# Gated convolution block, grouped biased attention block, residuals and final normalisation

A Trainium2 kernel in raw Bass, and a series of changes to it. Each change is traced through the code, then its result is given.

The kernel runs on raw engine queues in one block, and semaphores alone order the five queues. SP streams weight slabs into the ring `raw`, ACT and the Pool or DVE queue split each half slab into `w_hi` and `w_lo`, and PE multiplies the parts into `bank[0]` to `bank[3]` of the eight PSUM banks. The first half gates and convolves 16 channel tiles with 31 taps on DVE, and the second half runs 16 heads of three groups each: scores in `bank[2]` to `bank[4]`, softmax in `prob`, values through `bank[5]` and `bank[6]`, the head's result in `bank[7]`. Each stream has counted waits such as `mm_halves` and `lo_halves`, so a slot is refilled only when its last reader has counted. Where ACT and DVE both read a bank that holds two tiles, the waits count tiles in pairs.

## The inputs

The reference program's inputs, by name, type and shape:

~~~text
x: float32 [1, 256, 2048]
a_norm: float32 [1, 2048]
a_w_in: float32 [1, 2048, 6144]
a_conv_w: float32 [1, 31, 2048]
a_conv_b: float32 [1, 2048]
a_ln_g: float32 [1, 2048]
a_ln_b: float32 [1, 2048]
a_w_out: float32 [1, 2048, 2048]
kv_norm: float32 [2048]
w_kv: float32 [2048, 12288]
b_norm: float32 [1, 2048]
b_w_in: float32 [1, 2048, 8192]
b_w_out: float32 [1, 2048, 2048]
rel_bias: float32 [32, 16]
final_norm: float32 [2048]
~~~

## The kernel

This version passes the check below. Parts that the changes do not touch are left out, as marked.

~~~python
import math
from contextlib import ExitStack
import concourse.bass as bass
from concourse import mybir
import numpy as np
F32 = mybir.dt.float32
F32R = mybir.dt.float32r
ALU = mybir.AluOpType
ACT = mybir.ActivationFunctionType
AX = mybir.AxisListType
P = 128
S = 256
D = 2048
KT = D // P
TT = S // P
HEADS = D // P
GROUPS = ((128, 1), (512, 4), (2048, 16))
NG = len(GROUPS)
TAPS = 31
BUCKETS = 32
MAX_DISTANCE = 2048
EPS = 1e-6
MASKED = -1e30
SCALE = float(P) ** -0.5
SLAB = 2048
HALF = SLAB // 2
CHUNK = 512
CHUNKS = D // CHUNK
RKT = 4
BIAS_W = 2 * S
ROW_CONV_B, ROW_LN_G, ROW_LN_B, ROW_A_NORM, ROW_KV_NORM, ROW_B_NORM = range(TAPS, TAPS + 6)
ROWS = TAPS + 6
class Stream:
    def __init__(self, base, count, per_turn, ring, half_ring, lo_base):
        self.base, self.count, self.per_turn = base, count, per_turn
        self.ring, self.half_ring, self.lo_base = ring, half_ring, lo_base
    def slot(self, j):
        return RAW_SLOTS - self.ring + j % self.ring
    def half_slot(self, half):
        return HALF_SLOTS - self.half_ring + half % self.half_ring
    def slabs_before(self, turn):
        return self.base + turn * self.per_turn
    def mm_halves(self, turn, half):
        return 2 * self.base + turn * (2 * self.per_turn) + (half + 1)
    def lo_halves(self, turn, half):
        return self.lo_base + turn * (2 * self.per_turn) + (half + 1)
RAW_SLOTS, HALF_SLOTS = 5, 6
CONV = Stream(0, 3 * KT, 3, 3, 6, 0)
A_OUT = Stream(3 * KT, CHUNKS * KT // RKT, KT // RKT, 4, 4, 6 * KT)
QKV = Stream(A_OUT.base + A_OUT.count, HEADS * (3 * NG + 1), 3 * NG + 1, 5, 5, 0)
B_OUT = Stream(QKV.base + QKV.count, A_OUT.count, A_OUT.per_turn, 4, 4, A_OUT.lo_base + 2 * A_OUT.count)
def fills(stream, slot):
    n = 0
    for s in (CONV, A_OUT, QKV, B_OUT):
        if s is stream:
            return n
        if slot >= RAW_SLOTS - s.ring:
            n += s.count // s.ring
def positive(eng, sem, value):
    if not isinstance(value, int) or value > 0:
        eng.wait_ge(sem, value)
def build(nc, x, a_norm, a_w_in, a_conv_w, a_conv_b, a_ln_g, a_ln_b, a_w_out, kv_norm, w_kv, b_norm,
          b_w_in, b_w_out, rel_bias, final_norm, bucket_rows, out):
    ctx = ExitStack()
    with ctx:
        def sb(name, shape, dt=F32):
            return ctx.enter_context(nc.sbuf_tensor(name, shape, dt))
        def shared(*tensors):
            with ExitStack() as early:
                return [early.enter_context(nc.sbuf_tensor(n, s, d)) for n, s, d in tensors]
        def sem(name):
            return ctx.enter_context(nc.semaphore(name))
# ... lines 73 to 104 left out
        bank = [ctx.enter_context(nc.psum_tensor(f"bank{i}", [P, 512], F32)) for i in range(8)]
# ... lines 106 to 108 left out
        bias_dram = nc.dram_tensor("bias_dram", [HEADS, NG * BIAS_W], F32, kind="Internal")
        resid_dram = nc.dram_tensor("resid_dram", [P, TT, D], F32, kind="Internal")
# ... lines 111 to 123 left out
        mean_ready, centered, squared, var_part = sem("mean_ready"), sem("centered"), sem("squared"), sem("var_part")
        ln_std_ready, ln_rstd_ready = sem("ln_std_ready"), sem("ln_rstd_ready")
        ln_scaled, swished, y_ready, y_hi, y_lo = (
            sem("ln_scaled"), sem("swished"), sem("y_ready"), sem("y_hi"), sem("y_lo"))
        x1_added, x1_squared, x1_summed, resid_stored = (
            sem("x1_added"), sem("x1_squared"), sem("x1_summed"), sem("resid_stored"))
        x1_std, x1_rstd, x1_normed, x1_turned = sem("x1_std"), sem("x1_rstd"), sem("x1_normed"), sem("x1_turned")
        kv_hi, kv_lo, qb_hi, qb_lo = sem("kv_hi"), sem("kv_lo"), sem("qb_hi"), sem("qb_lo")
        bias_loaded, bias_added, max_ready, exp_done = (
            sem("bias_loaded"), sem("bias_added"), sem("max_ready"), sem("exp_done"))
        scores_done, v_turned, v_copied = sem("scores_done"), sem("v_turned"), sem("v_copied")
        z_tanh_ready, z_gate_ready = sem("z_tanh_ready"), sem("z_gate_ready")
        row_maxed, rden_ready, prob_ready, prob_turned, prob_copied = (
            sem("row_maxed"), sem("rden_ready"), sem("prob_ready"), sem("prob_turned"), sem("prob_copied"))
        attended, y2_ready, y2_hi, y2_lo = sem("attended"), sem("y2_ready"), sem("y2_hi"), sem("y2_lo")
        resid_in, gain_in = sem("resid_in"), sem("gain_in")
        x2_added, x2_squared, x2_summed, x2_std, x2_rstd = (
            sem("x2_added"), sem("x2_squared"), sem("x2_summed"), sem("x2_std"), sem("x2_rstd"))
        out_ready, out_stored = sem("out_ready"), sem("out_stored")
        sq_sum = stat[:, 0:2]
        std = stat[:, 2:4]
        rstd = stat[:, 4:6]
        sq_part = stat[:, 6:14].rearrange("p (t c) -> p t c", t=TT)
        row_max = stat[:, 14:16]
        neg_max = stat[:, 16:18]
        den = stat[:, 18:20]
        rden = stat[:, 20:22]
        scrap = stat[:, 22:23]
        def load_slab(sp, stream, turn, j, src):
            slot = stream.slot(j)
            if isinstance(turn, int) and turn == 0 and j < stream.ring:
                before = {id(CONV): None, id(A_OUT): CONV, id(QKV): A_OUT, id(B_OUT): QKV}[id(stream)]
                if before is not None:
                    last = 2 * (before.count + j - stream.ring + 1)
                    sp.wait_ge(lo_dve if before is QKV else lo_pool, before.lo_base + last)
            else:
                sp.wait_ge(lo_dve if stream is QKV else lo_pool,
                           stream.lo_halves(turn, 2 * (j - stream.ring) + 1))
            sp.dma_start(raw[:, slot, :], src).then_inc(raw_in[slot], 16)
        def split_hi(act, stream, turn, j):
            slot = stream.slot(j)
            loads = fills(stream, slot) + j // stream.ring + 1
            for half in (2 * j, 2 * j + 1):
                part = (half % 2) * HALF
                if half % 2 == 0:
                    act.wait_ge(raw_in[slot], 16 * (turn * (stream.per_turn // stream.ring) + loads))
                positive(act, mm_done, stream.mm_halves(turn, half - stream.half_ring))
                nc.scalar.activation(w_hi[:, stream.half_slot(half), :], raw[:, slot, part:part + HALF],
                                     ACT.Copy).then_inc(hi_done, 1)
        def split_lo(eng, stream, turn, j, done):
            slot = stream.slot(j)
            for half in (2 * j, 2 * j + 1):
                part = (half % 2) * HALF
                eng.wait_ge(hi_done, stream.mm_halves(turn, half))
                eng.tensor_tensor(w_lo[:, stream.half_slot(half), :], raw[:, slot, part:part + HALF],
                                  w_hi[:, stream.half_slot(half), :].bitcast(F32),
                                  ALU.subtract).then_inc(done, 1)
        def project(pe, stream, turn, j, dst, source, source_ready=None):
            for half in (2 * j, 2 * j + 1):
                slot = stream.half_slot(half)
                pe.wait_ge(lo_dve if stream is QKV else lo_pool, stream.lo_halves(turn, half))
                for k in range(KT // 2):
                    kt = (half % 2) * (KT // 2) + k
# ... lines 187 to 212 left out
        def out_slab(w, c, q):
            return w.rearrange("(kt p) n -> p kt n", p=P)[:, q * RKT:(q + 1) * RKT, c * CHUNK:(c + 1) * CHUNK]
        def head_slab(j, first_col):
            if j < 2 * NG:
                v, g = divmod(j, NG)
                return kv_cols[:, :, bass.ds(first_col + (2 * g + v) * D, P)]
            return q_cols[:, :, bass.ds(first_col + (j - 2 * NG) * D, P)]
        block = ctx.enter_context(nc.Block())
        @block.sync
        def _(sp):
            x_rows = x.rearrange("b (t p) d -> p (b t) d", p=P)
            for t in range(TT):
                sp.dma_start(x_sb[:, t, :], x_rows[:, t, :]).then_inc(x_in[t], 16)
            for j in range(3):
                load_slab(sp, CONV, 0, j, w_in_cols[:, :, j * D:j * D + P])
            with sp.Fori(1, KT) as c:
                cols = [sp.snap(c * P + j * D) for j in range(3)]
                for j in range(3):
                    load_slab(sp, CONV, c, j, w_in_cols[:, :, bass.ds(cols[j], P)])
            sp.wait_ge(vec_copied, NG)
            sp.dma_start(bias_dram.ap(), bias_vec).then_inc(vec_stored, 16)
            sp.wait_ge(vec_stored, 16)
            for c in range(CHUNKS):
                for q in range(A_OUT.per_turn):
                    load_slab(sp, A_OUT, c, q, out_slab(a_w_out[0], c, q))
            def load_bias(first):
                src = bass.AP(bias_dram, first, [[1, P], [BIAS_W, NG], [1, S]])
                sp.dma_start(bias[:, :, :], src).then_inc(bias_loaded, 16)
            for j in range(QKV.per_turn):
                load_slab(sp, QKV, 0, j, head_slab(j, 0))
                if j == 1:
                    sp.wait_ge(x1_turned, TT * KT)
                    sp.dma_start(resid_dram.ap(), x_sb[:, :, :]).then_inc(resid_stored, 16)
            load_bias(P)
            with sp.Fori(1, HEADS) as h:
                col = sp.snap(h * P)
                cols = [sp.snap(col + (2 * (j % NG) + j // NG) * D) if j < 2 * NG
                        else sp.snap(col + (j - 2 * NG) * D) for j in range(QKV.per_turn)]
                first = sp.snap(h * (NG * BIAS_W) + P)
                for j in range(QKV.per_turn):
                    w = kv_cols if j < 2 * NG else q_cols
                    load_slab(sp, QKV, h, j, w[:, :, bass.ds(cols[j], P)])
                sp.wait_ge(bias_added, 3 * h)
                load_bias(first)
            for c in range(CHUNKS):
                for q in range(B_OUT.per_turn):
                    load_slab(sp, B_OUT, c, q, out_slab(b_w_out[0], c, q))
                    if (c, q) == (0, 1):
                        sp.wait_ge(mm_done, QKV.mm_halves(HEADS - 1, 2 * QKV.per_turn - 1))
                        sp.wait_ge(resid_stored, 16)
                        sp.dma_start(resid[:, :, :], resid_dram.ap()).then_inc(resid_in, 16)
                        sp.dma_start(gain_row[:, :], final_norm.rearrange("(a n) -> a n", a=1)
                                     .partition_broadcast(P)[:, 0, :]).then_inc(gain_in, 16)
            out_rows = out.rearrange("b (t p) d -> p (b t) d", p=P)
            for t in range(TT):
                sp.wait_ge(out_ready, t + 1)
                sp.dma_start(out_rows[:, t, :], resid[:, t, :]).then_inc(out_stored, 16)
            sp.wait_ge(out_stored, 16 * TT)
        @block.gpsimd
        def _(pool):
            nc.gpsimd.memset(raw[BUCKETS:BUCKETS + 1, 0, NG * BIAS_W:NG * BIAS_W + HEADS],
                             MASKED).then_inc(rel_mask, 1)
            pool.wait_ge(rel_mask, 1)
            nc.gpsimd.memset(ident[:, :], 0.0).then_inc(consts, 1)
            nc.gpsimd.memset(mean_w[:, :], 1.0 / D).then_inc(consts, 1)
            pool.wait_ge(consts, 2)
            nc.gpsimd.affine_select(out=ident[:, :], in_=ident[:, :], compare_op=ALU.not_equal, fill=1.0,
                                    base=0, pattern=[[-1, P]], channel_multiplier=1).then_inc(consts, 1)
            with pool.Fori(0, KT) as c:
                for j in range(3):
                    split_lo(pool, CONV, c, j, lo_pool)
            with pool.Fori(0, CHUNKS) as c:
                for q in range(A_OUT.per_turn):
                    split_lo(pool, A_OUT, c, q, lo_pool)
            with pool.Fori(0, CHUNKS) as c:
                for q in range(B_OUT.per_turn):
                    split_lo(pool, B_OUT, c, q, lo_pool)
        @block.scalar
        def _(act):
# ... lines 292 to 295 left out
            act.dma_start(buckets, bucket_rows).then_inc(bias_in, 16)
            act.dma_start(rel[0:BUCKETS, :], rel_bias).then_inc(bias_in, 16)
            for t in range(TT):
                act.wait_ge(x_in[t], 16)
# ... lines 300 to 304 left out
            act.wait_ge(std_ready, 1)
            nc.scalar.activation(scrap, std[:, 0:1], ACT.Sigmoid).then_inc(std_ready, 1)
            split_hi(act, CONV, 0, 0)
            split_hi(act, CONV, 0, 1)
            act.wait_ge(param_ready, 2)
            for kt in range(KT):
                act.wait_ge(x_turned, 2 * TT * (kt // 2 + 1))
                nc.scalar.activation(act_a[:, kt, 0, :], bank[kt // 2][:, (kt % 2) * S:(kt % 2 + 1) * S],
                                     ACT.Copy, scale=param[:, kt, ROW_A_NORM:ROW_A_NORM + 1]).then_inc(in_hi, 1)
            def copy_upper(c, j):
                act.wait_ge(mm_done, CONV.mm_halves(c, 2 * j + 1))
                positive(act, summed, 3 * c + (j - 2 if j == 0 else 0))
                nc.scalar.activation(upper[:, j, :], bank[j][:, S:2 * S], ACT.Copy).then_inc(upper_copied, 1)
            def gate_b(c):
                act.wait_ge(summed, 3 * c + 2)
                positive(act, u_ready, c)
                nc.scalar.activation(b_sig[:, :], b_sum[:, :], ACT.Sigmoid).then_inc(b_gated, 1)
            def gate_z(c):
                act.wait_ge(summed, 3 * c + 3)
                positive(act, gate_ready, c)
                nc.scalar.activation(z_sig[:, :], z_sum[:, :], ACT.Sigmoid).then_inc(z_gated, 1)
            split_hi(act, CONV, 0, 2)
            copy_upper(0, 0)
            with act.Fori(1, KT) as c:
                split_hi(act, CONV, c, 0)
                copy_upper(c - 1, 1)
                split_hi(act, CONV, c, 1)
                gate_b(c - 1)
                copy_upper(c - 1, 2)
                split_hi(act, CONV, c, 2)
                gate_z(c - 1)
                copy_upper(c, 0)
# ... lines 337 to 358 left out
            def square_chunk(buf, c, added, done):
                for t in range(TT):
                    act.wait_ge(added, TT * c + t + 1)
                    nc.scalar.activation(xn[:, t, c * CHUNK:(c + 1) * CHUNK], buf[:, t, c * CHUNK:(c + 1) * CHUNK],
                                         ACT.Square, accum_out=sq_part[:, t, c:c + 1]).then_inc(done, 1)
            for n in range(2, A_OUT.count):
                c, q = divmod(n, A_OUT.per_turn)
                split_hi(act, A_OUT, c, q)
                if q == 2 and c > 0:
                    square_chunk(x_sb, c - 1, x1_added, x1_squared)
            split_hi(act, QKV, 0, 0)
            split_hi(act, QKV, 0, 1)
            square_chunk(x_sb, CHUNKS - 1, x1_added, x1_squared)
            act.wait_ge(x1_summed, 1)
            nc.scalar.activation(std, sq_sum, ACT.Sqrt, bias=stat[:, 23:24], scale=1.0 / D).then_inc(x1_std, 1)
            act.wait_ge(x1_std, 1)
            nc.scalar.activation(scrap, std[:, 0:1], ACT.Exp, scale=0.0).then_inc(x1_std, 1)
            for kt in range(KT):
                act.wait_ge(x1_turned, 2 * TT * (kt // 2 + 1))
                nc.scalar.activation(act_a[:, kt, 0, ::-1], bank[kt // 2][:, (kt % 2) * S:(kt % 2 + 1) * S],
                                     ACT.Copy, scale=param[:, kt, ROW_KV_NORM:ROW_KV_NORM + 1]).then_inc(kv_hi, 1)
            for kt in range(KT):
                act.wait_ge(kv_lo, 2 * (kt // 2 + 1))
                nc.scalar.activation(act_b[:, kt, 0, :], bank[kt // 2][:, (kt % 2) * S:(kt % 2 + 1) * S],
                                     ACT.Copy, scale=param[:, kt, ROW_B_NORM:ROW_B_NORM + 1]).then_inc(qb_hi, 1)
            def copy_upper_head(h, j):
                act.wait_ge(mm_done, QKV.mm_halves(h, 2 * j + 1))
                positive(act, summed, 3 * KT + h * QKV.per_turn + (j - 1))
                nc.scalar.activation(upper[:, j % 2, :], bank[j % 2][:, S:2 * S], ACT.Copy).then_inc(upper_copied, 1)
            def tanh_gate(h):
                act.wait_ge(summed, 3 * KT + (h + 1) * QKV.per_turn)
                nc.scalar.activation(z_tanh[:, :], z_t[:, :], ACT.Tanh, scale=0.5).then_inc(z_tanh_ready, 1)
            def copy_v(h):
                act.wait_ge(v_turned, h + 1)
                for b, (g0, n) in enumerate(((0, 2), (2, 1))):
                    nc.scalar.activation(v_rows[:, g0:g0 + n, :, :].rearrange("p g t d -> p (g t d)"),
                                         bank[5 + b][:, 0:n * S], ACT.Copy).then_inc(v_copied, 1)
            def exps(h):
                act.wait_ge(max_ready, h + 1)
                nc.scalar.activation(prob[:, 0:NG * P], prob[:, 0:NG * P], ACT.Exp, bias=neg_max[:, 0:1],
                                     accum_out=den[:, 0:1]).then_inc(exp_done, 1)
                nc.scalar.activation(prob[:, NG * P:], prob[:, NG * P:], ACT.Exp, bias=neg_max[:, 1:2],
                                     accum_out=den[:, 1:2]).then_inc(exp_done, 1)
            def copy_probs(h):
                act.wait_ge(prob_turned, h + 1)
                for g in range(NG):
                    nc.scalar.activation(prob_t[:, g, :], bank[2 + g][:, 0:3 * P], ACT.Copy).then_inc(prob_copied, 1)
            for j in range(2, QKV.per_turn):
                split_hi(act, QKV, 0, j)
# ... lines 408 to 422 left out
            last = HEADS - 1
            split_hi(act, B_OUT, 0, 0)
            copy_upper_head(last, QKV.per_turn - 2)
            split_hi(act, B_OUT, 0, 1)
            copy_upper_head(last, QKV.per_turn - 1)
            act.wait_ge(y2_ready, last)
            for kt in range(last):
                nc.scalar.activation(act_a[:, kt, 0, :], y2[:, kt, :], ACT.Copy).then_inc(y2_hi, 1)
            copy_v(last)
            tanh_gate(last)
            exps(last)
            split_hi(act, B_OUT, 0, 2)
            copy_probs(last)
            split_hi(act, B_OUT, 0, 3)
            act.wait_ge(y2_ready, HEADS)
            nc.scalar.activation(act_a[:, last, 0, :], y2[:, last, :], ACT.Copy).then_inc(y2_hi, 1)
            def square_out(c):
                for t in range(TT):
                    act.wait_ge(x2_added, TT * c + t + 1)
                    nc.scalar.activation(y2[:, 8 * t + 2 * c:8 * t + 2 * c + 2, :].rearrange("p k s -> p (k s)"),
                                         resid[:, t, c * CHUNK:(c + 1) * CHUNK], ACT.Square,
                                         accum_out=sq_part[:, t, c:c + 1]).then_inc(x2_squared, 1)
            for n in range(B_OUT.per_turn, B_OUT.count):
                c, q = divmod(n, B_OUT.per_turn)
                split_hi(act, B_OUT, c, q)
                if q == 2 and c > 0:
                    square_out(c - 1)
            square_out(CHUNKS - 1)
            act.wait_ge(x2_summed, 1)
            nc.scalar.activation(std, sq_sum, ACT.Sqrt, bias=stat[:, 23:24], scale=1.0 / D).then_inc(x2_std, 1)
        @block.vector
        def _(dve):
            nc.vector.memset(stat[:, 23:24], EPS).then_inc(eps_set, 1)
            nc.vector.memset(u[:, 0:TAPS - 1], 0.0).then_inc(eps_set, 1)
            dve.wait_ge(std_ready, 1)
            nc.vector.reciprocal(rstd, std).then_inc(rstd_ready, 1)
            dve.wait_ge(rstd_ready, 1)
            for t in range(TT):
                nc.vector.tensor_scalar(xn[:, t, :], x_sb[:, t, :], rstd[:, t:t + 1], None,
                                        ALU.mult).then_inc(x_normed, 1)
            for b in range(2):
                dve.wait_ge(rows_turned, b + 1)
                nc.vector.tensor_copy(param[:, 8 * b:8 * b + 8, :].rearrange("p k r -> p (k r)"),
                                      bank[6 + b][:, 0:8 * ROWS]).then_inc(param_ready, 1)
            for kt in range(KT):
                dve.wait_ge(in_hi, 2 * (kt // 2 + 1))
                if kt == 0:
                    dve.wait_ge(param_ready, 2)
                nc.vector.scalar_tensor_tensor(
                    out=act_a[:, kt, 1, :], in0=bank[kt // 2][:, (kt % 2) * S:(kt % 2 + 1) * S],
                    scalar=param[:, kt, ROW_A_NORM:ROW_A_NORM + 1], in1=act_a[:, kt, 0, :].bitcast(F32),
                    op0=ALU.mult, op1=ALU.subtract).then_inc(in_lo, 1)
            for g in range(NG):
                dve.wait_ge(vec_made, g + 1)
                nc.vector.tensor_copy(bias_vec[:, g * BIAS_W:(g + 1) * BIAS_W], bank[5 + g][0:HEADS, :]
                                      ).then_inc(vec_copied, 1)
            def add_halves(c, j, dst):
                dve.wait_ge(upper_copied, 3 * c + (j + 1))
                nc.vector.tensor_tensor(dst, bank[j][:, 0:S], upper[:, j, :], ALU.add).then_inc(summed, 1)
            def tap(c, k):
                acc = bank[3][:, (k % 2) * S:(k % 2 + 1) * S]
                dve.wait_ge(tap_done, c * (TAPS + 1) + k - 1 if k else c * (TAPS + 1))
                if k == 0:
                    nc.vector.tensor_scalar(acc, u[:, k:k + S], taps[:, k:k + 1], taps[:, TAPS:TAPS + 1],
                                            ALU.mult, ALU.add).then_inc(tap_done, 1)
                elif k == 1:
                    nc.vector.tensor_scalar(acc, u[:, k:k + S], taps[:, k:k + 1], None,
                                            ALU.mult).then_inc(tap_done, 1)
                else:
                    nc.vector.scalar_tensor_tensor(out=odd_taps[:, :] if k == TAPS - 2 else acc,
                                                   in0=u[:, k:k + S], scalar=taps[:, k:k + 1], in1=acc,
                                                   op0=ALU.mult, op1=ALU.add).then_inc(tap_done, 1)
            def join_taps(c, dst):
                dve.wait_ge(tap_done, c * (TAPS + 1) + TAPS)
                nc.vector.tensor_tensor(dst, bank[3][:, 0:S], odd_taps[:, :], ALU.add).then_inc(tap_done, 1)
            def load_taps(c, src):
                dve.wait_ge(u_ready, c + 1)
                nc.vector.tensor_copy(taps[:, :], src).then_inc(taps_copied, 1)
                dve.wait_ge(taps_copied, c + 1)
            def glu(c):
                dve.wait_ge(b_gated, c + 1)
                positive(dve, tap_done, c * (TAPS + 1))
                nc.vector.tensor_tensor(u[:, TAPS - 1:], a_sum[:, :], b_sig[:, :], ALU.mult).then_inc(u_ready, 1)
            def gate_out(c, dst):
                dve.wait_ge(z_gated, c + 1)
                nc.vector.tensor_tensor(dst, z_sum[:, :], z_sig[:, :], ALU.mult).then_inc(gate_ready, 1)
            add_halves(0, 0, a_sum[:, :])
            add_halves(0, 1, b_sum[:, :])
            glu(0)
            add_halves(0, 2, z_sum[:, :])
            with dve.Fori(1, KT) as c:
                tile_before = dve.snap(c - 1)
                dve.wait_ge(u_ready, c)
                add_halves(c, 0, a_sum[:, :])
                gate_out(c - 1, gate[:, bass.ds(tile_before, 1), :].rearrange("p a s -> p (a s)"))
# ... lines 518 to 525 left out
                glu(c)
                dve.wait_ge(gate_ready, c)
                add_halves(c, 2, z_sum[:, :])
            last = KT - 1
# ... lines 530 to 539 left out
            dve.wait_ge(ln_std_ready, 1)
            nc.vector.reciprocal(ln_rstd[:, :], ln_std[:, :]).then_inc(ln_rstd_ready, 1)
            dve.wait_ge(ln_rstd_ready, 1)
            dve.wait_ge(squared, 4)
            dve.wait_ge(gate_ready, KT)
            for kt in range(KT + 2):
                if kt < KT:
# ... lines 547 to 556 left out
            for c in range(CHUNKS):
# ... lines 558 to 560 left out
                for t in range(TT):
                    cols = x_sb[:, t, c * CHUNK:(c + 1) * CHUNK]
                    nc.vector.tensor_tensor(cols, bank[2 * (c % 2) + t][:, :], cols, ALU.add).then_inc(x1_added, 1)
            split_lo(dve, QKV, 0, 1, lo_dve)
            dve.wait_ge(x1_squared, TT * CHUNKS)
            nc.vector.tensor_reduce(sq_sum, sq_part, AX.X, ALU.add).then_inc(x1_summed, 1)
            dve.wait_ge(x1_std, 1)
            nc.vector.reciprocal(rstd, std).then_inc(x1_rstd, 1)
            dve.wait_ge(x1_rstd, 1)
            dve.wait_ge(x1_added, TT * CHUNKS)
            for t in range(TT):
                nc.vector.tensor_scalar(xn[:, t, :], x_sb[:, t, :], rstd[:, t:t + 1], None,
                                        ALU.mult).then_inc(x1_normed, 1)
            for kt in range(KT):
                dve.wait_ge(kv_hi, 2 * (kt // 2 + 1))
                nc.vector.scalar_tensor_tensor(
                    out=act_a[:, kt, 1, ::-1], in0=bank[kt // 2][:, (kt % 2) * S:(kt % 2 + 1) * S],
                    scalar=param[:, kt, ROW_KV_NORM:ROW_KV_NORM + 1], in1=act_a[:, kt, 0, ::-1].bitcast(F32),
                    op0=ALU.mult, op1=ALU.subtract).then_inc(kv_lo, 1)
            for kt in range(KT):
                dve.wait_ge(qb_hi, 2 * (kt // 2 + 1))
                nc.vector.scalar_tensor_tensor(
                    out=act_b[:, kt, 1, :], in0=bank[kt // 2][:, (kt % 2) * S:(kt % 2 + 1) * S],
                    scalar=param[:, kt, ROW_B_NORM:ROW_B_NORM + 1], in1=act_b[:, kt, 0, :].bitcast(F32),
                    op0=ALU.mult, op1=ALU.subtract).then_inc(qb_lo, 1)
            def head_sum(h, j):
                dst = [k_t, v_t, q_t][j // NG][:, j % NG, :] if j < 3 * NG else z_t[:, :]
                dve.wait_ge(upper_copied, 3 * KT + h * QKV.per_turn + (j + 1))
                nc.vector.tensor_tensor(dst, bank[j % 2][:, 0:S], upper[:, j % 2, :], ALU.add).then_inc(summed, 1)
            def biased_scores(h):
                dve.wait_ge(scores_done, h + 1)
                dve.wait_ge(bias_loaded, 16 * (h + 1))
                positive(dve, prob_turned, h)
                nc.vector.scalar_tensor_tensor(
                    out=prob[:, 0:NG * P].rearrange("p (g k) -> p g k", g=NG),
                    in0=bank[2][:, 0:NG * P].rearrange("p (g k) -> p g k", g=NG), scalar=SCALE,
                    in1=bias[:, :, 0:P], op0=ALU.mult, op1=ALU.add).then_inc(bias_added, 1)
                nc.vector.scalar_tensor_tensor(
                    out=prob[:, NG * P:NG * P + 2 * S].rearrange("p (g k) -> p g k", g=2),
                    in0=bank[3][:, 0:2 * S].rearrange("p (g k) -> p g k", g=2), scalar=SCALE,
                    in1=bias[:, 0:2, :], op0=ALU.mult, op1=ALU.add).then_inc(bias_added, 1)
                nc.vector.scalar_tensor_tensor(
                    out=prob[:, NG * P + 2 * S:], in0=bank[4][:, 0:S], scalar=SCALE,
                    in1=bias[:, 2, :], op0=ALU.mult, op1=ALU.add).then_inc(bias_added, 1)
                for t, cols in enumerate((prob[:, 0:NG * P], prob[:, NG * P:])):
                    dve.wait_ge(bias_added, 3 * h + (1 if t == 0 else 3))
                    nc.vector.tensor_reduce(row_max[:, t:t + 1], cols, AX.X, ALU.max).then_inc(row_maxed, 1)
                dve.wait_ge(row_maxed, 2 * (h + 1))
                nc.vector.tensor_scalar(neg_max, row_max, -1.0, None, ALU.mult).then_inc(max_ready, 1)
            def normalise(h):
                dve.wait_ge(exp_done, 2 * (h + 1))
                nc.vector.reciprocal(rden, den).then_inc(rden_ready, 1)
                dve.wait_ge(rden_ready, h + 1)
                for t, cols in enumerate((prob[:, 0:NG * P], prob[:, NG * P:])):
                    nc.vector.tensor_scalar(cols, cols, rden[:, t:t + 1], None, ALU.mult).then_inc(prob_ready, 1)
            def gated(h, dst):
                dve.wait_ge(z_tanh_ready, h + 1)
                nc.vector.scalar_tensor_tensor(out=z_gate[:, :], in0=z_tanh[:, :], scalar=1.0, in1=z_t[:, :],
                                               op0=ALU.add, op1=ALU.mult).then_inc(z_gate_ready, 1)
                dve.wait_ge(z_gate_ready, h + 1)
                dve.wait_ge(attended, h + 1)
                nc.vector.scalar_tensor_tensor(out=dst, in0=bank[7][:, 0:S], scalar=0.5, in1=z_gate[:, :],
                                               op0=ALU.mult, op1=ALU.mult).then_inc(y2_ready, 1)
            for j in range(2, QKV.per_turn):
                split_lo(dve, QKV, 0, j, lo_dve)
                if j == 2:
                    dve.wait_ge(x1_turned, TT * KT)
                head_sum(0, j - 2)
            with dve.Fori(1, HEADS) as h:
# ... lines 630 to 655 left out
            gated(last, y2[:, last, :])
            dve.wait_ge(y2_hi, HEADS)
            nc.vector.tensor_tensor(act_a[:, last, 1, :], y2[:, last, :], act_a[:, last, 0, :].bitcast(F32),
                                    ALU.subtract).then_inc(y2_lo, 1)
            dve.wait_ge(resid_in, 16)
            for c in range(CHUNKS):
                dve.wait_ge(mm_done, B_OUT.mm_halves(c, 2 * B_OUT.per_turn - 1))
                for t in range(TT):
                    cols = resid[:, t, c * CHUNK:(c + 1) * CHUNK]
                    nc.vector.tensor_tensor(cols, bank[2 * (c % 2) + t][:, :], cols, ALU.add).then_inc(x2_added, 1)
            dve.wait_ge(x2_squared, TT * CHUNKS)
            nc.vector.tensor_reduce(sq_sum, sq_part, AX.X, ALU.add).then_inc(x2_summed, 1)
            dve.wait_ge(x2_std, 1)
            nc.vector.reciprocal(rstd, std).then_inc(x2_rstd, 1)
            dve.wait_ge(x2_rstd, 1)
            dve.wait_ge(x2_added, TT * CHUNKS)
# ... lines 672 to 676 left out
        def _(pe):
# ... lines 678 to 685 left out
            def turn_rows(turned, kt):
                for t in range(TT):
                    nc.tensor.transpose(bank[kt // 2][:, (kt % 2) * S + t * P:(kt % 2) * S + (t + 1) * P],
                                        xn[:, t, kt * P:(kt + 1) * P], ident[:, :]).then_inc(turned, 1)
# ... lines 690 to 694 left out
            pe.wait_ge(bias_in, 32)
            pe.wait_ge(rel_mask, 1)
            pe.wait_ge(in_lo, KT)
            for g in range(NG):
# ... lines 699 to 702 left out
            with pe.Fori(1, KT) as c:
                for j in range(3):
                    pe.wait_ge(summed, 3 * c + (j - 2))
                    project(pe, CONV, c, j, bank[j], act_a)
            for kt in range(KT):
                if kt in (0, KT - 1):
                    pe.wait_ge(tap_done, (TAPS + 1) * (KT - 1 if kt == 0 else KT))
                mm = nc.tensor.matmul(bank[4][:, 0:S], mean_w[:, :], conv[:, kt, :], start=(kt == 0),
                                      stop=(kt == KT - 1))
# ... lines 712 to 718 left out
            for c in range(CHUNKS):
                if c >= 2:
                    pe.wait_ge(x1_added, TT * (c - 1))
                for q in range(A_OUT.per_turn):
                    out_project(pe, A_OUT, c, q, bank[2 * (c % 2):2 * (c % 2) + 2], act_a,
                                y_lo if c == 0 else None)
            pe.wait_ge(x1_normed, TT)
            for kt in range(KT):
                turn_rows(x1_turned, kt)
            def scores(h):
                pe.wait_ge(summed, 3 * KT + h * QKV.per_turn + (3 * NG))
                positive(pe, prob_copied, NG * h)
                for g in range(NG):
                    nc.tensor.matmul(bank[2][:, g * P:(g + 1) * P], q_t[:, g, 0:P], k_t[:, g, P:2 * P],
                                     start=True, stop=True)
                for g in range(NG):
                    dst = bank[3][:, g * S:(g + 1) * S] if g < 2 else bank[4][:, 0:S]
                    mm = nc.tensor.matmul(dst, q_t[:, g, P:2 * P], k_t[:, g, :], start=True, stop=True)
                mm.then_inc(scores_done, 1)
            def turn_v(h):
                positive(pe, v_copied, 2 * h)
                for g in range(NG):
                    for t in range(TT):
                        at = (g % 2) * S + t * P
                        mm = nc.tensor.transpose(bank[5 + g // 2][:, at:at + P], v_t[:, g, t * P:(t + 1) * P],
                                                 ident[:, :])
                mm.then_inc(v_turned, 1)
            def turn_probs(h):
                pe.wait_ge(prob_ready, 2 * (h + 1))
                for g in range(NG):
                    late = NG * P + g * S
                    for n, col in enumerate((g * P, late + P, late)):
                        mm = nc.tensor.transpose(bank[2 + g][:, n * P:(n + 1) * P], prob[:, col:col + P], ident[:, :])
                mm.then_inc(prob_turned, 1)
            def attend(h):
                pe.wait_ge(prob_copied, NG * (h + 1))
                pe.wait_ge(v_copied, 2 * (h + 1))
                positive(pe, y2_ready, h)
                for g in range(NG):
                    nc.tensor.matmul(bank[7][:, 0:S], v_rows[:, g, 1, :], prob_t[:, g, 0:S], start=(g == 0), stop=False)
                for g in range(NG):
                    mm = nc.tensor.matmul(bank[7][:, P:S], v_rows[:, g, 0, :], prob_t[:, g, S:S + P],
                                          start=False, stop=(g == NG - 1))
                mm.then_inc(attended, 1)
            def head_slab_product(h, j, ready=None):
                if isinstance(h, int) and h == 0 and j < 2:
                    pe.wait_ge(qb_lo, 2 * (j + 1))
                else:
                    pe.wait_ge(summed, 3 * KT + h * QKV.per_turn + (j - 1))
                project(pe, QKV, h, j, bank[j % 2], act_a if j < 2 * NG else act_b, ready)
            for j in range(QKV.per_turn):
# ... lines 770 to 781 left out
            for c in range(CHUNKS):
                if c >= 2:
                    pe.wait_ge(x2_added, TT * (c - 1))
                if c == 1:
                    pe.wait_ge(prob_copied, NG * HEADS)
                if c == 0:
                    pe.wait_ge(summed, 3 * KT + HEADS * QKV.per_turn)
                    scores(last)
                    turn_v(last)
# ... lines 791 to 796 left out
INPUTS = ["x", "a_norm", "a_w_in", "a_conv_w", "a_conv_b", "a_ln_g", "a_ln_b", "a_w_out", "kv_norm", "w_kv",
# ... lines 798 to 812 left out
def kernel(**inputs):
    import concourse.bacc as bacc
    from concourse.bass_utils import run_bass_kernel_spmd
    nc = bacc.Bacc("TRN2", target_bir_lowering=False, num_devices=1)
    arrays = {name: np.ascontiguousarray(inputs[name]) for name in INPUTS}
    arrays["bucket_rows"] = bucket_table()
    args = [nc.dram_tensor(f"{n}_dram", a.shape, mybir.dt.from_np(a.dtype), kind="ExternalInput").ap()
            for n, a in arrays.items()]
    out = nc.dram_tensor("out_dram", (1, S, D), F32, kind="ExternalOutput").ap()
    build(nc, *args, out)
    done = run_bass_kernel_spmd(nc, [{f"{n}_dram": a for n, a in arrays.items()}], core_ids=[0])
    return done.results[0]["out_dram"]
~~~

## The check

Each version is built for the chip and then run in the instruction-level simulator with its race detector on. The run must end, and the outputs must be finite and agree with the reference within bounds. A version can fail by a data race (a PSUM bank conflict among them), a semaphore race, a deadlock, NaN or inf, wrong values, a read of memory that it has not written, or a refusal by the build. The simulator fills memory that was never written with NaN and refuses most reads of bytes that still belong to an earlier tile.

## Change 1, to the kernel above

~~~diff
--- before.py
+++ after.py
@@ -313,15 +313,16 @@
                                      ACT.Copy, scale=param[:, kt, ROW_A_NORM:ROW_A_NORM + 1]).then_inc(in_hi, 1)
             def copy_upper(c, j):
                 act.wait_ge(mm_done, CONV.mm_halves(c, 2 * j + 1))
-                positive(act, summed, 3 * c + (j - 2 if j == 0 else 0))
+                if j == 0:
+                    positive(act, summed, 3 * c - 2)
+                else:
+                    act.wait_ge(summed, 3 * c + 1)
                 nc.scalar.activation(upper[:, j, :], bank[j][:, S:2 * S], ACT.Copy).then_inc(upper_copied, 1)
             def gate_b(c):
                 act.wait_ge(summed, 3 * c + 2)
-                positive(act, u_ready, c)
                 nc.scalar.activation(b_sig[:, :], b_sum[:, :], ACT.Sigmoid).then_inc(b_gated, 1)
             def gate_z(c):
                 act.wait_ge(summed, 3 * c + 3)
-                positive(act, gate_ready, c)
                 nc.scalar.activation(z_sig[:, :], z_sum[:, :], ACT.Sigmoid).then_inc(z_gated, 1)
             split_hi(act, CONV, 0, 2)
             copy_upper(0, 0)
@@ -481,7 +482,8 @@
                 nc.vector.tensor_tensor(dst, bank[j][:, 0:S], upper[:, j, :], ALU.add).then_inc(summed, 1)
             def tap(c, k):
                 acc = bank[3][:, (k % 2) * S:(k % 2 + 1) * S]
-                dve.wait_ge(tap_done, c * (TAPS + 1) + k - 1 if k else c * (TAPS + 1))
+                if k >= 2:
+                    dve.wait_ge(tap_done, c * (TAPS + 1) + (k - 1))
                 if k == 0:
                     nc.vector.tensor_scalar(acc, u[:, k:k + S], taps[:, k:k + 1], taps[:, TAPS:TAPS + 1],
                                             ALU.mult, ALU.add).then_inc(tap_done, 1)
@@ -590,7 +592,6 @@
             def biased_scores(h):
                 dve.wait_ge(scores_done, h + 1)
                 dve.wait_ge(bias_loaded, 16 * (h + 1))
-                positive(dve, prob_turned, h)
                 nc.vector.scalar_tensor_tensor(
                     out=prob[:, 0:NG * P].rearrange("p (g k) -> p g k", g=NG),
                     in0=bank[2][:, 0:NG * P].rearrange("p (g k) -> p g k", g=NG), scalar=SCALE,
@@ -736,7 +737,6 @@
                     mm = nc.tensor.matmul(dst, q_t[:, g, P:2 * P], k_t[:, g, :], start=True, stop=True)
                 mm.then_inc(scores_done, 1)
             def turn_v(h):
-                positive(pe, v_copied, 2 * h)
                 for g in range(NG):
                     for t in range(TT):
                         at = (g % 2) * S + t * P
@@ -753,7 +753,6 @@
             def attend(h):
                 pe.wait_ge(prob_copied, NG * (h + 1))
                 pe.wait_ge(v_copied, 2 * (h + 1))
-                positive(pe, y2_ready, h)
                 for g in range(NG):
                     nc.tensor.matmul(bank[7][:, 0:S], v_rows[:, g, 1, :], prob_t[:, g, 0:S], start=(g == 0), stop=False)
                 for g in range(NG):
~~~

The change drops waits from `gate_b`, `gate_z`, `biased_scores`, `turn_v`, `attend` and the first two calls of `tap`, and rewrites the `summed` wait in `copy_upper`. Two things are to be checked: whether `turn_probs(h - 1)` has finished reading `prob` before `biased_scores(h)` overwrites it, and whether `gated(h - 1)` has finished reading `bank[7]` before `attend(h)` writes it.

`scores(h)` keeps `positive(pe, prob_copied, NG * h)`, so its matmuls start only after 3h copies. The last of these belongs to `copy_probs(h - 1)`, which waited until `prob_turned` stood at h. That count comes from the last transpose of `turn_probs(h - 1)`, and the TensorE page of the Trainium skill states that matmuls finish in program order. `biased_scores(h)` waits for `scores_done` at h + 1, so head h - 1 has read all of `prob` before the overwrite.

DVE makes eight of head 0's ten `head_sum` calls before `with dve.Fori(1, HEADS) as h:`, and `gated(last, y2[:, last, :])` follows the 15 trips. At ten sums and one `gated` a trip, trip h holds the `gated` of head h - 1 and ends with `summed` at 48 + 10h + 8. `scores(h)` needs 48 + 10h + 9, a later sum on the same FIFO queue. `attend(h)` needs `prob_copied` at 3(h + 1), which goes back through `prob_ready`, `exp_done`, `max_ready` and `scores_done` to that `scores(h)`. The read of `bank[7]` for head h - 1 has therefore ended.

Verdict: it passes the check.

Result: the version passed the check.

## Change 2, on top of change 1

~~~diff
--- before.py
+++ after.py
@@ -580,7 +580,7 @@
                     scalar=param[:, kt, ROW_KV_NORM:ROW_KV_NORM + 1], in1=act_a[:, kt, 0, ::-1].bitcast(F32),
                     op0=ALU.mult, op1=ALU.subtract).then_inc(kv_lo, 1)
             for kt in range(KT):
-                dve.wait_ge(qb_hi, 2 * (kt // 2 + 1))
+                dve.wait_ge(qb_hi, kt + 1)
                 nc.vector.scalar_tensor_tensor(
                     out=act_b[:, kt, 1, :], in0=bank[kt // 2][:, (kt % 2) * S:(kt % 2 + 1) * S],
                     scalar=param[:, kt, ROW_B_NORM:ROW_B_NORM + 1], in1=act_b[:, kt, 0, :].bitcast(F32),
@@ -592,6 +592,7 @@
             def biased_scores(h):
                 dve.wait_ge(scores_done, h + 1)
                 dve.wait_ge(bias_loaded, 16 * (h + 1))
+                positive(dve, prob_turned, h)
                 nc.vector.scalar_tensor_tensor(
                     out=prob[:, 0:NG * P].rearrange("p (g k) -> p g k", g=NG),
                     in0=bank[2][:, 0:NG * P].rearrange("p (g k) -> p g k", g=NG), scalar=SCALE,
@@ -728,7 +729,6 @@
                 turn_rows(x1_turned, kt)
             def scores(h):
                 pe.wait_ge(summed, 3 * KT + h * QKV.per_turn + (3 * NG))
-                positive(pe, prob_copied, NG * h)
                 for g in range(NG):
                     nc.tensor.matmul(bank[2][:, g * P:(g + 1) * P], q_t[:, g, 0:P], k_t[:, g, P:2 * P],
                                      start=True, stop=True)
~~~

The change makes the `qb_hi` wait count single tiles, restores the `prob_turned` wait in `biased_scores` and removes the `prob_copied` wait from `scores`. Two things are to be checked: whether ACT and DVE stay off the same `bank[kt // 2]` at one time in the `qb_hi` loop, and whether `copy_probs(h - 1)` has read `bank[2]` to `bank[4]` before `scores(h)` overwrites them.

ACT's loop waits `act.wait_ge(kv_lo, 2 * (kt // 2 + 1))`, which is 2 for both `kt` 0 and `kt` 1. It then copies columns 0 to 255 of `bank[0]` and, that wait being met already, columns 256 to 511. Each copy adds one to `qb_hi`. DVE's first instruction now waits for `qb_hi` at 1, which the first copy alone supplies, and reads columns 0 to 255 of `bank[0]`. No wait ties it to ACT's second copy, so both engines may read `bank[0]` together. The PSUM page of the Trainium skill counts two reads of one bank and quadrant by different engines as a collision, disjoint columns included. This is a data race on `bank[0]`.

At the other place, eight of head 0's sums precede DVE's head loop, and each trip adds ten. `scores(h)` waits for `summed` at 48 + 10h + 9, beyond the 48 + 10h + 8 that trip h leaves. That trip ran the `gated` of head h - 1, which waited for `attended` at h; `attend(h - 1)` had waited for `prob_copied` at 3h. That place holds.

Verdict: it fails with a data race.

Result: the version failed with a data race.

~~~text
PsumBankConflict: PSUM bank conflict (core 0): DVE READ(bank0) and the earlier Activation READ(bank0) both use PSUM bank 0, partitions 0-31, and nothing orders them: the earlier instruction is Activation instruction #306 and engine DVE is only synchronized with Activation instructions through #305. Two engines may not access one 2048-byte PSUM bank within the same 32-partition quadrant at the same time, reads included and whether or not their bytes overlap (here partitions 0-127 on Activation and 0-127 on DVE): the bank is one single-ported RAM per partition and the hardware does not arbitrate. On trn2 the NEFF runs to completion and NRT reports TRAINIUM_NC_ERROR_TYPE_PSUM_COLLISION (NRT_EXEC_COMPLETED_WITH_ERR, code 1004), a colliding read can return corrupted data and a colliding Activation or DVE write is mostly dropped; measured for every pairing of a PE write, an Activation read or write and a DVE read or write in one block, clean across quadrants and across banks. Order the two with a semaphore wait, or put them on different banks. (neuron-cc's scheduler fences such pairs, in a pass concourse does not run; Tile serializes the accesses to each PSUM bank.)
[cut]
~~~

## Change 3, on top of change 1

~~~diff
--- before.py
+++ after.py
@@ -482,8 +482,7 @@
                 nc.vector.tensor_tensor(dst, bank[j][:, 0:S], upper[:, j, :], ALU.add).then_inc(summed, 1)
             def tap(c, k):
                 acc = bank[3][:, (k % 2) * S:(k % 2 + 1) * S]
-                if k >= 2:
-                    dve.wait_ge(tap_done, c * (TAPS + 1) + (k - 1))
+                dve.wait_ge(tap_done, c * (TAPS + 1) + k - 1 if k else c * (TAPS + 1))
                 if k == 0:
                     nc.vector.tensor_scalar(acc, u[:, k:k + S], taps[:, k:k + 1], taps[:, TAPS:TAPS + 1],
                                             ALU.mult, ALU.add).then_inc(tap_done, 1)
@@ -592,6 +591,7 @@
             def biased_scores(h):
                 dve.wait_ge(scores_done, h + 1)
                 dve.wait_ge(bias_loaded, 16 * (h + 1))
+                positive(dve, prob_turned, h)
                 nc.vector.scalar_tensor_tensor(
                     out=prob[:, 0:NG * P].rearrange("p (g k) -> p g k", g=NG),
                     in0=bank[2][:, 0:NG * P].rearrange("p (g k) -> p g k", g=NG), scalar=SCALE,
@@ -753,6 +753,7 @@
             def attend(h):
                 pe.wait_ge(prob_copied, NG * (h + 1))
                 pe.wait_ge(v_copied, 2 * (h + 1))
+                positive(pe, y2_ready, h)
                 for g in range(NG):
                     nc.tensor.matmul(bank[7][:, 0:S], v_rows[:, g, 1, :], prob_t[:, g, 0:S], start=(g == 0), stop=False)
                 for g in range(NG):
~~~

The change restores the `tap_done` wait for every `k` in `tap`, the `prob_turned` wait in `biased_scores` and the `y2_ready` wait in `attend`. Two things are to be checked: whether earlier instructions alone bring `tap_done` to each count that `tap` waits for, and whether `y2_ready` can reach `h` without anything that `attend(h)` itself must first produce.

For each tile `c`, the 31 calls of `tap` and one `join_taps` give `tap_done` 32 increments, all from DVE. At tap k, with k at least 1, earlier instructions supply 32c + k, and the wait asks for 32c + k - 1. At k = 0 the wait asks for 32c, the total of the tiles before. `glu(c)`, which makes the `u` that this tap reads, already waited for that same count where it is above 0. Every count comes from instructions ahead in DVE's own FIFO queue.

`y2_ready` reaches h with the `gated` of head h - 1. That call waits for `z_tanh_ready` and `attended` at h, which `tanh_gate(h - 1)` and `attend(h - 1)` give. DVE runs it in loop trip h, which ends with `summed` at 48 + 10h + 8. The wait on `prob_copied` that opens `attend(h)` depends on `scores(h)`, which needs 48 + 10h + 9. So PE passes that wait only after `gated` has counted, and the restored wait asks nothing of `attend(h)`. Restored waits take no ordering away from the version it starts from.

Verdict: it passes the check.

Result: the version passed the check.

## Change 4, on top of change 3

~~~diff
--- before.py
+++ after.py
@@ -443,7 +443,7 @@
                     nc.scalar.activation(y2[:, 8 * t + 2 * c:8 * t + 2 * c + 2, :].rearrange("p k s -> p (k s)"),
                                          resid[:, t, c * CHUNK:(c + 1) * CHUNK], ACT.Square,
                                          accum_out=sq_part[:, t, c:c + 1]).then_inc(x2_squared, 1)
-            for n in range(B_OUT.per_turn, B_OUT.count):
+            for n in range(2, B_OUT.count):
                 c, q = divmod(n, B_OUT.per_turn)
                 split_hi(act, B_OUT, c, q)
                 if q == 2 and c > 0:
@@ -591,7 +591,6 @@
             def biased_scores(h):
                 dve.wait_ge(scores_done, h + 1)
                 dve.wait_ge(bias_loaded, 16 * (h + 1))
-                positive(dve, prob_turned, h)
                 nc.vector.scalar_tensor_tensor(
                     out=prob[:, 0:NG * P].rearrange("p (g k) -> p g k", g=NG),
                     in0=bank[2][:, 0:NG * P].rearrange("p (g k) -> p g k", g=NG), scalar=SCALE,
@@ -728,7 +727,6 @@
                 turn_rows(x1_turned, kt)
             def scores(h):
                 pe.wait_ge(summed, 3 * KT + h * QKV.per_turn + (3 * NG))
-                positive(pe, prob_copied, NG * h)
                 for g in range(NG):
                     nc.tensor.matmul(bank[2][:, g * P:(g + 1) * P], q_t[:, g, 0:P], k_t[:, g, P:2 * P],
                                      start=True, stop=True)
@@ -753,7 +751,6 @@
             def attend(h):
                 pe.wait_ge(prob_copied, NG * (h + 1))
                 pe.wait_ge(v_copied, 2 * (h + 1))
-                positive(pe, y2_ready, h)
                 for g in range(NG):
                     nc.tensor.matmul(bank[7][:, 0:S], v_rows[:, g, 1, :], prob_t[:, g, 0:S], start=(g == 0), stop=False)
                 for g in range(NG):
~~~

The change starts the last `B_OUT` loop on ACT at 2 and removes the `prob_turned`, `prob_copied` and `y2_ready` waits from `biased_scores`, `scores` and `attend`. Two things are to be checked: whether `copy_probs(h - 1)` has read `bank[2]` to `bank[4]` before `scores(h)` overwrites them, and whether ACT runs `split_hi` exactly once per `B_OUT` slab, as the `hi_done` counts require.

`scores(h)` waits for `summed` at 48 + 10h + 9. DVE enters its head loop with 48 + 8 and adds ten a trip, so trip h, with the `gated` of head h - 1, is over. That `gated` waited for `attended` at h, and `attend(h - 1)` for `prob_copied` at 3h. `copy_probs(h - 1)` has read `bank[2]` to `bank[4]`; that place holds.

ACT's tail still calls `split_hi(act, B_OUT, 0, 2)` and `split_hi(act, B_OUT, 0, 3)`, and `for n in range(2, B_OUT.count):` calls both again. Slab 2 lies in slot 1 + 2 = 3. Fills of that slot are 16 + 4 + 32 before `B_OUT`, so both calls wait for 16 * 53 = 848.

The first call lets Pool split slab 2 and bring `lo_pool` to 128 + 6 = 134. That is all SP awaits before loading chunk 1's slab 2 into slot 3, the 54th fill. The repeated call reads `raw` there on the stale 848, unordered against that DMA: a data race. Its extra `hi_done` counts would also release Pool early, but each follows the bad read.

Verdict: it fails with a data race.

Result: the version failed with a data race.

~~~text
RaceCondition: Single-core race (core 0)
READ(raw) without proper synchronization with prior op WRITE(raw) that updates raw_in3 to 864, but this READ only waited on raw_in3 >= 848. The prior op is SDMA packets on HWDGE queue of SP (qSPDynamicHW) engines 0,1,2,3,4,5,6,7,8,9,10,11,12,13,14,15 (#252 on engine 0).
Prior Instruction I-244 :  SP DMACopy wait:S[lo_pool]>=134 out=[dt.float32@raw_set+6144:[[10240, 128], [512, 4], [1, 512]]] in=[dt.float32@b_w_out_dram_set+2097664:[[2048, 128], [262144, 4], [1, 512]]] queue=qSPDynamicHW mode=Copy oob_is_err=True cce_op=AluOpType.bypass single_packet=False ant_dge_precooked=True  update:S[raw_in3]+=16
[cut]
~~~

## Change 5, to the kernel above

~~~diff
--- before.py
+++ after.py
@@ -465,7 +465,7 @@
                 nc.vector.tensor_copy(param[:, 8 * b:8 * b + 8, :].rearrange("p k r -> p (k r)"),
                                       bank[6 + b][:, 0:8 * ROWS]).then_inc(param_ready, 1)
             for kt in range(KT):
-                dve.wait_ge(in_hi, 2 * (kt // 2 + 1))
+                dve.wait_ge(in_hi, kt + 1)
                 if kt == 0:
                     dve.wait_ge(param_ready, 2)
                 nc.vector.scalar_tensor_tensor(
@@ -572,7 +572,7 @@
                 nc.vector.tensor_scalar(xn[:, t, :], x_sb[:, t, :], rstd[:, t:t + 1], None,
                                         ALU.mult).then_inc(x1_normed, 1)
             for kt in range(KT):
-                dve.wait_ge(kv_hi, 2 * (kt // 2 + 1))
+                dve.wait_ge(kv_hi, kt + 1)
                 nc.vector.scalar_tensor_tensor(
                     out=act_a[:, kt, 1, ::-1], in0=bank[kt // 2][:, (kt % 2) * S:(kt % 2 + 1) * S],
                     scalar=param[:, kt, ROW_KV_NORM:ROW_KV_NORM + 1], in1=act_a[:, kt, 0, ::-1].bitcast(F32),
~~~

The change makes the DVE waits on `in_hi` and `kv_hi` count one tile at a time, where they counted two. Two things are to be checked: whether a count of `kt + 1` means that the high part of tile `kt` in `act_a` is written before DVE reads it, and whether ACT and DVE stay off the same `bank[kt // 2]` at one time in both loops.

ACT's loop adds one to `in_hi` per tile, in order, and its queue is a strict FIFO. A count of `kt + 1` therefore means that tiles 0 to `kt` have their high part in `act_a`. The `kv_hi` loop has the same one increment per tile, with the tile's reversed columns in `act_a` written by the instruction that counts. So the data that DVE subtracts is present in both loops.

The banks hold two tiles each. ACT's wait `act.wait_ge(x_turned, 2 * TT * (kt // 2 + 1))` is 4 for `kt` 0 and 1, so it reads columns 0 to 255 of `bank[0]` and goes on to columns 256 to 511. DVE's first `scalar_tensor_tensor` now needs `in_hi` at 1 and `param_ready` at 2, and ACT itself waited for that `param_ready` before the loop. Neither covers ACT's second copy. DVE can read `bank[0]` during it, which the PSUM page of the Trainium skill calls a collision even between reads of disjoint columns. The `kv_hi` loop repeats the fault, but both queues reach it later. The data race is on `bank[0]`.

Verdict: it fails with a data race.

Result: the version failed with a data race.

~~~text
PsumBankConflict: PSUM bank conflict (core 0): DVE READ(bank0) and the earlier Activation READ(bank0) both use PSUM bank 0, partitions 0-31, and nothing orders them: the earlier instruction is Activation instruction #19 and engine DVE is only synchronized with Activation instructions through #18. Two engines may not access one 2048-byte PSUM bank within the same 32-partition quadrant at the same time, reads included and whether or not their bytes overlap (here partitions 0-127 on Activation and 0-127 on DVE): the bank is one single-ported RAM per partition and the hardware does not arbitrate. On trn2 the NEFF runs to completion and NRT reports TRAINIUM_NC_ERROR_TYPE_PSUM_COLLISION (NRT_EXEC_COMPLETED_WITH_ERR, code 1004), a colliding read can return corrupted data and a colliding Activation or DVE write is mostly dropped; measured for every pairing of a PE write, an Activation read or write and a DVE read or write in one block, clean across quadrants and across banks. Order the two with a semaphore wait, or put them on different banks. (neuron-cc's scheduler fences such pairs, in a pass concourse does not run; Tile serializes the accesses to each PSUM bank.)
[cut]
~~~
